# A change to a kernel

A Trainium2 kernel in Tile. Each change is traced through the code before it is run; then its result is given, and at the end why.

## The inputs

From the reference program:

~~~python
D_MODEL = 2048
BATCH = 1
SEQ = 256
DEPTH = 1
D_MIX = D_MODEL
HEAD_DIM = 64
NSA_HEADS = 16
NSA_KV_GROUPS = 2
NSA_REP = NSA_HEADS // NSA_KV_GROUPS
NSA_WIDTH = NSA_HEADS * HEAD_DIM
KV_WIDTH = NSA_KV_GROUPS * HEAD_DIM
CMP_BLOCK = 32
CMP_STRIDE = 16
CMP_HIDDEN = 256
SEL_BLOCK = 64
SEL_TOPK = 16
WINDOW = 512
Q_BLOCK = 128
FORCED_SCORE = 1.0e4
SSM_WIDTH = D_MIX - NSA_WIDTH
SSM_HEADDIM = 64
SSM_HEADS = SSM_WIDTH // SSM_HEADDIM
SSM_GROUPS = 4
SSM_REP = SSM_HEADS // SSM_GROUPS
SSM_STATE = 128
CONV_WIDTH = 4
CHUNK = 256
XBC_WIDTH = SSM_WIDTH + 2 * SSM_GROUPS * SSM_STATE
ROPE_THETA = 500000.0
ROT_DIM = HEAD_DIM // 4
N_EXPERT_GROUPS = 4
EXPERTS_PER_GROUP = 8
N_EXPERTS = N_EXPERT_GROUPS * EXPERTS_PER_GROUP
EXPERT_TOPK = 2
D_EXPERT = 512
MOE_BLOCK = 128
DEEPNORM_ALPHA = (2 * DEPTH) ** 0.25
DEEPNORM_BETA = (8 * DEPTH) ** -0.25
NORM_EPS = 1e-5
PROJ_WIDTHS = (NSA_WIDTH, 6 * KV_WIDTH, 3 * NSA_HEADS, SSM_WIDTH, XBC_WIDTH, SSM_HEADS)
~~~

The reference program's inputs, by name, type and shape:

~~~text
x: float32 [1, 256, 2048]
positions: int32 [1, 256]
w_in: float32 [1, 2048, 4928]
cmp_k_pe: float32 [1, 32, 64]
cmp_k_w1: float32 [1, 2048, 256]
cmp_k_b1: float32 [1, 256]
cmp_k_w2: float32 [1, 256, 64]
cmp_v_pe: float32 [1, 32, 64]
cmp_v_w1: float32 [1, 2048, 256]
cmp_v_b1: float32 [1, 256]
cmp_v_w2: float32 [1, 256, 64]
conv_w: float32 [1, 4, 1, 2048]
conv_b: float32 [1, 2048]
dt_bias: float32 [1, 16]
a_log: float32 [1, 16]
d_skip: float32 [1, 16]
ssm_norm_w: float32 [1, 1024]
w_out: float32 [1, 2048, 2048]
ln1_g: float32 [1, 2048]
ln1_b: float32 [1, 2048]
w_router_group: float32 [1, 2048, 4]
b_router_group: float32 [1, 4]
w_router_expert: float32 [1, 2048, 32]
b_router_expert: float32 [1, 32]
w_gate: float32 [1, 32, 2048, 512]
w_up: float32 [1, 32, 2048, 512]
w_down: float32 [1, 32, 512, 2048]
ln2_g: float32 [1, 2048]
ln2_b: float32 [1, 2048]
~~~

## The kernel

This version passes the check below. Parts that the changes do not touch are left out, as marked.

~~~python
import math
from contextlib import ExitStack
import numpy as np
import concourse.bass as bass
import concourse.tile as tile
from concourse import mybir
from concourse._compat import with_exitstack
F32 = mybir.dt.float32
F32R = mybir.dt.float32r
BF16 = mybir.dt.bfloat16
I32 = mybir.dt.int32
AF = mybir.ActivationFunctionType
OP = mybir.AluOpType
X = mybir.AxisListType.X
PSUM = bass.MemoryType.PSUM
P = 128
T = 256
D = 2048
KT = D // P
NEG = -1.0e30
ALPHA = 2.0 ** 0.25
# ... lines 22 to 25 left out
TWO_PI_2 = float(np.float32(2 * math.pi - 6.28125))
TWO_PI_3 = float(np.float32(2 * math.pi - 6.28125 - float(np.float32(2 * math.pi - 6.28125))))
MAGIC = 12582912.0
NE = 32
CAP = 64
FE = 512
# ... lines 32 to 35 left out
QS = (14, 15)
KS = 16
YN_HI, YN_LO = 17, 18
XBC = (19, 20)
XTOK = (19, 20)
EARLY, CMP = 16, 19
CW1 = ((14, 15), (17, 18))
KHL, QHL = 20, (17, 20)
DXS, U2, ZS = 14, 15, 16
# ... lines 45 to 52 stand in the diff
def block_kernel(ctx: ExitStack, tc: tile.TileContext, I: dict, out: bass.AP):
    nc = tc.nc
    pe, dve, act, pool = nc.tensor, nc.vector, nc.scalar, nc.gpsimd
    consts = ctx.enter_context(tc.tile_pool(name="consts", bufs=1))
    big = ctx.enter_context(tc.tile_pool(name="big", bufs=1))
    ps = ctx.enter_context(tc.tile_pool(name="ps", bufs=1, space=PSUM))
    ctx.enter_context(tc.manual_schedule())
# ... lines 60 to 66 stand in the diff
    w_in, w_out = I["w_in"][0], I["w_out"][0]
    x_tok = [slot(XTOK[a], f"xtok{a}") for a in range(2)]
    def load_x(c):
        for a in range(2):
            nc.sync.dma_start(x_tok[a][:, c * 512:(c + 1) * 512], I["x"][0][a * P:(a + 1) * P, c * 512:(c + 1) * 512])
    early = slot(EARLY, "early")
    w_gd = early[:, :KT * 64].rearrange("p (k c) -> p k c", c=64)
    ident = consts.tile([P, P], F32, name="ident")
    dve.memset(ident, 1.0)
    pool.affine_select(ident, ident, pattern=[[1, P]], compare_op=OP.is_equal, fill=0.0, base=0,
                       channel_multiplier=-1)
    fctx = ExitStack()
# ... lines 79 to 84 stand in the diff
    nc.scalar.dma_start(pos_i, I["positions"][0].rearrange("(a p) -> p a", p=P))
    posc_i = fr.tile([16, 1], I32, name="posc_i")
    dve.memset(posc_i, 0)
    pa = I["positions"]
    nc.scalar.dma_start(posc_i[0:15, :], bass.AP(tensor=pa.tensor, offset=pa.offset + 31, ap=[[16, 15], [1, 1]]))
    dtb = fr.tile([P, 16], F32, name="dtb")
    nega = fr.tile([P, 16], F32, name="nega")
    dsk = fr.tile([P, 16], F32, name="dsk")
    cw2v = fr.tile([P, 2, 64], F32, name="cw2v")
    off, at = {}, 0
    for n, r in rows:
        off[n] = at
        at += r
    def load_gd(c):
        r = slice(512 * c, 512 * (c + 1))
        nc.sync.dma_start(w_gd[:, 4 * c:4 * c + 4, 0:48], w_in[r, 1792:1840].rearrange("(k p) c -> p k c", p=P))
        nc.sync.dma_start(w_gd[:, 4 * c:4 * c + 4, 48:64], w_in[r, 4912:4928].rearrange("(k p) c -> p k c", p=P))
    def load_small():
# ... lines 103 to 108 stand in the diff
        nc.gpsimd.dma_start(cw2v, I["cmp_v_w2"][0].rearrange("(k p) c -> p k c", p=P))
        nc.gpsimd.dma_start(ln1[:, 0], I["ln1_g"][0].rearrange("(p k) -> p k", p=P))
        nc.gpsimd.dma_start(ln1[:, 1], I["ln1_b"][0].rearrange("(p k) -> p k", p=P))
    identb = consts.tile([P, P], BF16, name="identb")
    identr = consts.tile([P, P], F32R, name="identr")
    maskb = consts.tile([P, P], BF16, name="maskb")
    dve.memset(maskb, 0.0)
    pool.affine_select(maskb, maskb, pattern=[[-1, P]], compare_op=OP.is_ge, fill=NEG, base=0,
                       channel_multiplier=1)
    sel = consts.tile([P, 2, 64], F32, name="sel")
    dve.memset(sel, 1.0)
    for j in range(2):
        pool.affine_select(sel[:, j], sel[:, j], pattern=[[-2, 64]], compare_op=OP.is_equal, fill=0.0, base=-j,
                           channel_multiplier=1)
    tri = consts.tile([P, T], F32, name="tri")
    dve.memset(tri, 1.0)
    pool.affine_select(tri, tri, pattern=[[1, T]], compare_op=OP.is_ge, fill=0.0, base=0,
                       channel_multiplier=-1)
    cm01 = consts.tile([P, 2, 16], F32, name="cm01")
    dve.memset(cm01, 1.0)
    pool.affine_select(cm01, cm01, pattern=[[P, 2], [-16, 16]], compare_op=OP.is_ge, fill=0.0, base=-31,
                       channel_multiplier=1)
    blockm = consts.tile([P, 8], F32, name="blockm")
    dve.memset(blockm, 1.0)
    pool.affine_select(blockm, blockm, pattern=[[-16, 8]], compare_op=OP.is_ge, fill=0.0, base=0,
                       channel_multiplier=1)
    pool.affine_select(blockm, blockm, pattern=[[16, 8]], compare_op=OP.is_ge, fill=0.0, base=15,
                       channel_multiplier=-1)
    oh2 = early[:64, 1408:1440].rearrange("p (j c) -> p j c", j=2)
    dve.memset(oh2, 1.0)
    for j in range(2):
        pool.affine_select(oh2[:, j], oh2[:, j], pattern=[[-1, 16]], compare_op=OP.is_equal, fill=0.0, base=-32 * j,
                           channel_multiplier=1)
    psel2 = early[:, 1280:1408].rearrange("p (j v c) -> p j v c", j=2, v=2)
    dve.memset(psel2, 1.0)
    for j in range(2):
        pool.affine_select(psel2[:, j], psel2[:, j], pattern=[[-64, 2], [-1, 32]], compare_op=OP.is_equal, fill=0.0,
                           base=-32 * j, channel_multiplier=1)
    psel = consts.tile([P, 2, 32], F32, name="psel")
    dve.tensor_add(psel, psel2[:, 0], psel2[:, 1])
    ones = consts.tile([P, P], F32, name="ones")
    dve.memset(ones, 1.0)
    onesb = consts.tile([P, P], BF16, name="onesb")
    dve.memset(onesb, 1.0)
    strictb = consts.tile([P, P], BF16, name="strictb")
    dve.memset(strictb, 1.0)
    pool.affine_select(strictb, strictb, pattern=[[1, P]], compare_op=OP.is_gt, fill=0.0, base=0,
                       channel_multiplier=-1)
# ... lines 157 to 163 stand in the diff
    pool.iota(bi, pattern=[[1, 8]], base=0, channel_multiplier=0, allow_small_or_imprecise_dtypes=True)
    ln1 = consts.tile([P, 2, KT], F32, name="ln1")
    dve.tensor_copy(identb, ident)
    dve.tensor_copy(identr, ident)
    cmneg = consts.tile([P, 2, 16], F32, name="cmneg")
    dve.tensor_scalar(cmneg, cm01, -1.0, -NEG, op0=OP.add, op1=OP.mult)
    ohr = consts.tile([64, 16], F32R, name="ohr")
    dve.tensor_add(ohr, oh2[:, 0], oh2[:, 1])
    chunks = [("a", 1024, 320), ("kv", 1280, 512), ("q0", 0, 512), ("q1", 512, 512)]
# ... lines 173 to 177 left out
    def load(i):
# ... lines 179 to 181 left out
        src = w_out if n[0] == "o" else w_in
# ... lines 183 to 205 left out
    xh = [slot(XT_HI[h], f"xh{h}", F32R).rearrange("p (k t) -> p k t", t=T) for h in range(2)]
    xl = [slot(XT_LO[h], f"xl{h}", F32R).rearrange("p (k t) -> p k t", t=T) for h in range(2)]
    def x_t(c):
        for a in range(2):
            pt = bank("t", "p_xt")
            for k in range(4):
                pe.transpose(pt[:, k * P:(k + 1) * P], x_tok[a][:, (4 * c + k) * P:(4 * c + k + 1) * P], ident)
            ptv = pt.rearrange("p (k t) -> p k t", k=4)
            k0 = 4 * (c % 2)
            hi = xh[c // 2][:, k0:k0 + 4, a * P:(a + 1) * P]
            act.copy(hi, ptv)
            dve.tensor_tensor(xl[c // 2][:, k0:k0 + 4, a * P:(a + 1) * P], ptv, f(hi), op=OP.subtract)
    cw1 = []
    def load_cw1():
        for kv, sl in enumerate(CW1):
            src = I["cmp_k_w1" if kv == 0 else "cmp_v_w1"][0].rearrange("(k p) c -> p k c", p=P)
            tl = [slot(s, "cw1").rearrange("p (k c) -> p k c", c=256) for s in sl]
# ... lines 223 to 235 stand in the diff
        ang = fr.tile([n, cols, 2, 8], F32, name=name + "_ang")
        for j in range(8):
            dve.tensor_scalar(ang[:, :, :, j], pf.to_broadcast([n, cols, 2]), float(INV_FREQ[j]), None, op0=OP.mult)
        k = fr.tile([n, cols, 2, 8], F32, name=name + "_k")
        dve.tensor_scalar(k[:, :, 0], ang[:, :, 0], 1.0 / (2 * math.pi), 0.25, op0=OP.mult, op1=OP.add)
        dve.tensor_scalar(k[:, :, 1], ang[:, :, 1], 1.0 / (2 * math.pi), None, op0=OP.mult)
        dve.tensor_scalar(k, k, MAGIC, None, op0=OP.add)
        dve.tensor_scalar(k, k, -MAGIC, None, op0=OP.add)
        kf = k.rearrange("p a b c -> p (a b c)")
        af = ang.rearrange("p a b c -> p (a b c)")
        for c in (TWO_PI_1, TWO_PI_2, TWO_PI_3):
            dve.scalar_tensor_tensor(af, kf, -c, af, op0=OP.mult, op1=OP.add)
        dve.tensor_scalar(ang[:, :, 0], ang[:, :, 0], math.pi / 2, None, op0=OP.add)
        dve.tensor_scalar(ang, ang, 3.1415925, -3.1415925, op0=OP.min, op1=OP.max)
        act.activation(tab, ang, AF.Sin)
    def rope(dst, src, cos, sin, tmp):
        x1, x2 = src[..., 0:8], src[..., 8:16]
        dve.tensor_mul(tmp[..., 0:8], x2, sin)
        dve.tensor_mul(tmp[..., 8:16], x1, sin)
# ... lines 255 to 262 left out
    def mm(i):
# ... lines 264 to 271 left out
        if n[0] in "xz":
            for j in range(4):
                dst = pb[j // 2][:, (j % 2) * T:(j % 2 + 1) * T]
                s = slice(j * P, (j + 1) * P)
                for k in range(4):
                    kt = 4 * k4 + k
                    pe.matmul(dst, hi[:, k, s], xk(xh, kt), start=(first and k == 0 and j % 2 == 0), stop=False,
                              skip_group_check=True)
                    pe.matmul(dst, hi[:, k, s], xk(xl, kt), start=False, stop=False, skip_group_check=True)
                    pe.matmul(dst, lo[:, k, s], xk(xh, kt), start=False, stop=(last and k == 3),
                              skip_group_check=True)
        else:
            for a in range(2):
                s = slice(a * P, (a + 1) * P)
                dst = pb[a][:, :w]
# ... lines 287 to 305 left out
    acc = {}
    stats = {}
    def evac(n):
# ... lines 309 to 318 left out
        elif n == "kv":
            for a in range(2):
# ... lines 321 to 327 left out
                tmp = wk.tile([P, 2, 2, 16], F32, name="krt", tag="qrt")
# ... lines 329 to 336 left out
        elif n[0] == "q":
            for a in range(2):
# ... lines 339 to 343 left out
                tmp = wk.tile([P, 8, 16], F32, name="qrt")
                src = wk.tile([P, 8, 16], F32, name="qrs")
# ... lines 346 to 351 left out
        elif n[0] == "x":
# ... lines 353 to 357 left out
            for b in range(2):
                cts = [4 * q4 + 2 * b + j for j in range(2)]
                src = [pb[b][:, j * T:(j + 1) * T] for j in range(2)]
                dst = [xbc[q4 // 2][:, ct % 8] for ct in cts]
# ... lines 362 to 387 left out
        act.activation(gf, gf, AF.Exp, scale=-1.0)
# ... lines 389 to 394 left out
        act.activation(dneg, dneg, AF.Ln, bias=1.0)
# ... lines 396 to 411 left out
        zero = wk.tile([64, T], F32, name="zero", tag="w1")
# ... lines 413 to 450 left out
        pt = bank("t", "p_hidt")
# ... lines 452 to 537 left out
    def cmp_probs_t(g):
        pt = bank("t", "p_pct")
# ... lines 540 to 543 left out
    PR, PT = {}, {}
    def scores(h):
        g, hh = h // 8, h % 8
        pr = wk.tile([P, 2, 2, T], F32, name="pr")
        nm = wk.tile([P, 2, 2], F32, name="nm")
# ... lines 549 to 567 left out
    def probs_t(h):
        pr = PR.pop(h)
        PT[h] = wk.tile([P, 2, 384], F32, name="pT")
        for y in range(2):
            pt = bank("t", "p_pt")[:, :384]
# ... lines 573 to 576 left out
    def heads_out(hp):
# ... lines 578 to 589 left out
        pe.matmul(po, vcb[g][:, 2 * hq:2 * hq + 2].rearrange("p h d -> p (h d)"), pcT[g], start=False, stop=True,
                  skip_group_check=True)
# ... lines 592 to 598 left out
    def xs_t(j, a):
# ... lines 600 to 602 left out
        pt = bank("t", "p_xs")
# ... lines 604 to 630 left out
    def heads_y(i):
        dc, dxs, u2 = ssm.pop(("dc", i)), ssm["dxs"], ssm["u2"]
        py = bank("o", "p_y")[:, :T]
        for u in range(2):
            pe.matmul(py[64 * u:64 * u + 64, :], dxs[:, 0, 2 * i + u], dc[:, u, :T], start=True, stop=False,
                      skip_group_check=True)
        for u in range(2):
            pe.matmul(py[64 * u:64 * u + 64, P:], dxs[:, 1, 2 * i + u], dc[:, u, T:], start=False, stop=True,
                      skip_group_check=True)
# ... lines 640 to 650 left out
    def group_norm(g):
        u2 = ssm["u2"]
        if g == 0:
            yh["1"] = slot(YS_HI, "ys_hi", F32R).rearrange("p (c t) -> p c t", t=T)
            yl["1"] = slot(YS_LO, "ys_lo", F32R).rearrange("p (c t) -> p c t", t=T)
        sq = wk.tile([P, 2, T], F32, name="sq", tag="w2")
        act.activation(sq, u2[:, 2 * g:2 * g + 2], AF.Square)
        pv = bank("t", "p_var")[:, :T]
        for n in range(2):
            pe.matmul(pv, ones, sq[:, n], start=(n == 0), stop=(n == 1))
        rs = wk.tile([P, T], F32, name="rs", tag="w1")
        act.activation(rs, pv, AF.Sqrt, scale=1.0 / 256.0, bias=epsc)
        dve.reciprocal(rs, rs)
        nw0 = off["ssm_norm_w"]
        for i in (2 * g, 2 * g + 1):
            dve.scalar_tensor_tensor(u2[:, i], u2[:, i], pcol[:, nw0 + i:nw0 + i + 1], rs, op0=OP.mult, op1=OP.mult)
            act.copy(yh["1"][:, i], u2[:, i])
            dve.tensor_tensor(yl["1"][:, i], u2[:, i], f(yh["1"][:, i]), op=OP.subtract)
    def reload_x():
        for a in range(2):
# ... lines 671 to 676 stand in the diff
    at_piece(0, x_t, 1)
    at_piece(1, x_t, 2)
    at_piece(2, x_t, 3)
    at_piece(2, load_cw1)
    at_piece(2, rope_table, cs, pos_i, P, 2, "cs")
    at_piece(3, rope_table, csc, posc_i, 16, 1, "csc")
    at_piece(3, params)
    at_piece(4, cmp_blocks, 0)
    at_piece(5, cmp_blocks, 1)
    at_piece(5, gates_dt)
    at_piece(8, cmp_hidden)
    at_piece(9, cmp_gelu)
    at_piece(9, keys_t, 0)
    at_piece(9, cmp_values_rep, 0)
    at_piece(10, cmp_keys)
    at_piece(10, cmp_values, 0)
    at_piece(11, keys_t, 1)
    at_piece(11, cmp_keys_t)
    at_piece(11, decay_sums)
# ... lines 696 to 700 left out
    at_piece(19, queries_t, 1, 1)
    at_piece(20, cmp_scores, 1)
    at_piece(24, cmp_values_rep, 1)
    for h in range(16):
        at_piece(16 + h, probs_t, h)
        if h % 2:
            at_piece(17 + h, heads_out, h // 2)
    at_piece(25, cmp_values, 1)
    at_piece(25, cmp_probs_t, 1)
    for h in range(16):
        at_piece(14 + h, scores, h)
    at_piece(32, xbc_silu)
    for j in range(2):
        for a in range(2):
            at_piece(33 + j, xs_t, j, a)
    for i in range(8):
        at_piece(34 + i, decays, i)
        at_piece(36 + i, heads_y, i)
    at_piece(39, reload_x)
# ... lines 720 to 725 stand in the diff
    load_small()
    for i in range(NP):
        split(i + 2)
# ... lines 729 to 870 stand in the diff
            for u in range(2):
# ... lines 872 to 894 stand in the diff
            for u in range(2):
                s = slice(64 * u, 64 * u + 64)
                dve.tensor_scalar(S[:, a, s], S[:, a, s], wt[:, a, 2 * pr + u:2 * pr + u + 1], None, op0=OP.mult)
        pt = bank("o", "p_sw")[:, :T]
        for a in range(2):
            pe.transpose(pt[:, a * P:(a + 1) * P], S[:, a], ident)
# ... lines 901 to 933 stand in the diff
                tl = [ring["tiles"].pop((nm, 2 * pr + u, q)) for u in range(2)]
                for k in range(4):
                    kk = 4 * q + k
# ... lines 937 to 951 stand in the diff
        aT = mw.tile([P, 4, P], F32, name="aT")
        act.copy(aT, pt.rearrange("p (q s) -> p q s", q=4))
        late = None
        for c in range(4):
            tl = [ring["tiles"].pop(("d", 2 * pr + u, c)) for u in range(2)]
            py = bank("acc", "p_dn")
            for q in range(4):
# ... lines 959 to 1003 stand in the diff
        e = nc.values_load(tabi[0:1, bass.ds(b, 1)], engines=[mybir.EngineType.SP], min_val=0, max_val=NE - 1)
        indb = ov.tile([P, NE], F32, name="indb")
        dve.tensor_copy(indb, ind[:, bass.ds(b, 1), :].rearrange("p o e -> p (o e)"))
        baseb = ov.tile([P, 1], F32, name="baseb")
        dve.tensor_copy(baseb, base[:, bass.ds(b, 1)])
        S = ov.tile([P, 2, P], F32, name="oS", tag="S")
        rs = ov.tile([P, 2, 2], F32, name="ors")
        for a in range(2):
            t1 = ov.tile([P, NE], F32, name="ot1")
            dve.tensor_mul(t1, R[:, a], indb)
            dve.reduce_sum(rs[:, a, 0:1], t1, axis=X)
            dve.tensor_sub(rs[:, a, 0:1], rs[:, a, 0:1], baseb)
# ... lines 1016 to 1023 stand in the diff
        for a in range(2):
            pe.transpose(pt[:, a * P:(a + 1) * P], S[:, a], ident)
        swT = ov.tile([P, T], F32, name="oswT", tag="swT")
        act.copy(swT, pt)
        pg, pu = bank("s", "p_gate"), bank("s", "p_up")
# ... lines 1029 to 1035 stand in the diff
                for k in range(4):
                    kk = 4 * q + k
                    pe.matmul(pp, xg[:, kk], t[:, k], start=(kk == 0), stop=(kk == KT - 1))
        am = ov.tile([P, FE], F32, name="oam", tag="am")
        act.activation(am, pg, AF.Silu)
        dve.tensor_mul(am, am, pu)
        pt = bank("o", "p_at")
        for q in range(4):
            pe.transpose(pt[:, q * P:(q + 1) * P], am[:, q::4], ident)
# ... lines 1045 to 1070 stand in the diff
_INS = ['x', 'positions', 'w_in', 'cmp_k_pe', 'cmp_k_w1', 'cmp_k_b1', 'cmp_k_w2', 'cmp_v_pe', 'cmp_v_w1',
        'cmp_v_b1', 'cmp_v_w2', 'conv_w', 'conv_b', 'dt_bias', 'a_log', 'd_skip', 'ssm_norm_w', 'w_out', 'ln1_g',
        'ln1_b', 'w_router_group', 'b_router_group', 'w_router_expert', 'b_router_expert', 'w_gate', 'w_up',
        'w_down', 'ln2_g', 'ln2_b']
def kernel(**inputs):
    import concourse.bacc as bacc
    from concourse.bass_utils import run_bass_kernel_spmd
    nc = bacc.Bacc("TRN2", target_bir_lowering=False, num_devices=1)
    arrays, aps = {}, {}
# ... lines 1080 to 1088 left out
~~~

## The check

Each version is built for the chip and then run in the instruction-level simulator with its race detector on. The run must end, and the outputs must be finite and agree with the reference within bounds. A version can fail by a data race, a semaphore race, a deadlock, NaN or inf, wrong values, a read of memory that it has not written, or a refusal by the build. The simulator fills memory that was never written with NaN and refuses most reads of bytes that still belong to an earlier tile. Tile gives a tile its slot at its first write; tiles of one tag take their slots in the order in which the code first writes them, while other ready work may be reordered; a deadlock over slots is found when the kernel is built.

## Change 1, to the kernel above

~~~diff
--- before.py
+++ after.py
@@ -45,8 +45,10 @@
 YS_HI, YS_LO = 10, 11
 ACC = (12, 13)
 HP = (17, 18)
-XGS = (19, 20)
-RING = (14, 15, 16, 0, 1, 2, 3, 4, 5, 6, 7, 8, 9, 10, 11)
+RT = 19
+XGS = 19
+RING = (20, 14, 16, 15, 21, 22, 0, 1, 2, 3, 8, 9, 4, 5, 6, 7, 10, 11)
+OVER = (4, 5, 6, 7)
 def bcast_rows(ap, n=P):
     return bass.AP(tensor=ap.tensor, offset=ap.offset, ap=[[0, n]] + [list(d) for d in ap.ap])
 @with_exitstack
@@ -60,7 +62,10 @@
     BANKS = {"acc": 3, "s": 2, "t": 2, "o": 1}
     def bank(tag, name, dt=F32):
         return ps.tile([P, 512], dt, name=name, tag=tag, bufs=BANKS[tag])
+    extra = {}
     def slot(i, name, dt=F32):
+        if i > 20:
+            return extra[0].tile([P, 2048], dt, name=name, tag=f"s{i}")
         return big.tile([P, 2048], dt, name=name, tag=f"s{i}")
     def f(ap):
         return ap.bitcast(F32)
@@ -79,6 +84,7 @@
     fr = fctx.enter_context(tc.tile_pool(name="front", bufs=1))
     wk = fctx.enter_context(tc.tile_pool(name="fwork", bufs=2))
     prm = early[:124, 1024:1152]
+    prm2 = early[:32, 1440:1568]
     rows = [("conv_w", 64), ("conv_b", 16), ("ssm_norm_w", 8), ("cmp_k_b1", 2), ("cmp_v_b1", 2),
             ("cmp_k_pe", 16), ("cmp_v_pe", 16)]
     pos_i = fr.tile([P, 2], I32, name="pos_i")
@@ -103,6 +109,8 @@
         for n, r in rows:
             a = I[n]
             nc.sync.dma_start(prm[off[n]:off[n] + r, :], bass.AP(tensor=a.tensor, offset=a.offset, ap=[[P, r], [1, P]]))
+        for j, n in enumerate(("ln1_g", "ln1_b")):
+            nc.gpsimd.dma_start(prm2[16 * j:16 * j + 16, :], I[n][0].rearrange("(k p) -> k p", p=P))
         nc.gpsimd.dma_start(dtb, bcast_rows(I["dt_bias"][0]))
         nc.gpsimd.dma_start(nega, bcast_rows(I["a_log"][0]))
         nc.gpsimd.dma_start(dsk, bcast_rows(I["d_skip"][0]))
@@ -157,7 +165,7 @@
     epsc = consts.tile([P, 1], F32, name="epsc")
     dve.memset(epsc, EPS)
     slots = consts.tile([P, P], F32, name="slots")
-    pool.iota(slots, pattern=[[1, P]], base=0, channel_multiplier=0, allow_small_or_imprecise_dtypes=True)
+    pool.iota(slots, pattern=[[1, P]], base=1, channel_multiplier=0, allow_small_or_imprecise_dtypes=True)
     desc = consts.tile([P, NE], F32, name="desc")
     pool.iota(desc, pattern=[[-1, NE]], base=NE, channel_multiplier=0, allow_small_or_imprecise_dtypes=True)
     bi = consts.tile([P, 8], F32, name="bi")
@@ -223,13 +231,14 @@
             for h in range(2):
                 nc.sync.dma_start(tl[h], src[:, 8 * h:8 * h + 8])
             cw1.append(tl)
-    pcol = fr.tile([P, 124], F32, name="pcol")
+    pcol = fr.tile([P, 156], F32, name="pcol")
     cs = fr.tile([P, 2, 2, 8], F32, name="cs")
     csc = fr.tile([16, 1, 2, 8], F32, name="csc")
     def params():
         p_prm = bank("t", "p_prm")
         pe.transpose(p_prm[:, :124], prm, ident[:124, :124])
-        dve.tensor_copy(pcol, p_prm[:, :124])
+        pe.transpose(p_prm[:, 124:156], prm2, ident[:32, :32])
+        dve.tensor_copy(pcol, p_prm[:, :156])
     def rope_table(tab, pos, n, cols, name):
         pf = fr.tile([n, cols, 1], F32, name=name + "_pf")
         dve.tensor_copy(pf[:, :, 0], pos)
@@ -671,6 +680,40 @@
             acc[a] = slot(ACC[a], f"acc{a}")
             nc.gpsimd.dma_start(acc[a], I["x"][0][a * P:(a + 1) * P])
             stats[a] = consts.tile([P, 4, 6], F32, name=f"st{a}")
+    rt = {}
+    def load_router():
+        t = slot(RT, "rt")
+        rt["w"] = t[:, :576].rearrange("p (k c) -> p k c", c=36)
+        rt["at"] = [t[:, 576 + 512 * j:1088 + 512 * j].rearrange("p (k t) -> p k t", k=4) for j in range(2)]
+        rt["bw"] = t[:, 1600:1672].rearrange("p (v c) -> p v c", v=2)
+        rt["cw"] = t[:, 1672:1744].rearrange("p (v c) -> p v c", v=2)
+        rt["b"] = t[:, 1744:1780]
+        nc.gpsimd.dma_start(rt["w"][:, :, 0:4], I["w_router_group"][0].rearrange("(k p) c -> p k c", p=P))
+        nc.gpsimd.dma_start(rt["w"][:, :, 4:36], I["w_router_expert"][0].rearrange("(k p) c -> p k c", p=P))
+        nc.gpsimd.dma_start(rt["b"][:, 0:4], bcast_rows(I["b_router_group"][0]))
+        nc.gpsimd.dma_start(rt["b"][:, 4:36], bcast_rows(I["b_router_expert"][0]))
+    def router_weights():
+        tmp = slot(RT + 1, "rtt")[:, :576].rearrange("p (k c) -> p k c", c=36)
+        dve.tensor_tensor(tmp, rt["w"], pcol[:, 140:156, None].to_broadcast([P, KT, 36]), op=OP.mult)
+        dve.tensor_reduce(rt["bw"][:, 1], tmp.rearrange("p k c -> p c k"), axis=X, op=OP.add)
+        dve.tensor_tensor(rt["w"], rt["w"], pcol[:, 124:140, None].to_broadcast([P, KT, 36]), op=OP.mult)
+        dve.tensor_reduce(rt["bw"][:, 0], rt["w"].rearrange("p k c -> p c k"), axis=X, op=OP.add)
+    def router_sums():
+        pw = bank("t", "p_rw")[:, :72]
+        pe.matmul(pw, ones, rt["bw"].rearrange("p v c -> p (v c)"), start=True, stop=True)
+        dve.tensor_scalar(rt["cw"][:, 0], pw[:, :36], -1.0, None, op0=OP.mult)
+        dve.tensor_tensor(rt["cw"][:, 1], pw[:, 36:], rt["b"], op=OP.add)
+    def sums_t(c, a):
+        pt = bank("t", "p_at")
+        for k in range(4):
+            pe.transpose(pt[:, k * P:(k + 1) * P], acc[a][:, c * 512 + k * P:c * 512 + (k + 1) * P], ident)
+        (dve.tensor_copy if a else act.copy)(rt["at"][a], pt.rearrange("p (k t) -> p k t", k=4))
+    def router(c, a):
+        if c == 0 and a == 0:
+            rt["lg"] = bank("s", "p_lg")[:, :72].rearrange("p (a c) -> p a c", a=2)
+        for k in range(4):
+            pe.matmul(rt["lg"][:, a], rt["at"][a][:, k], rt["w"][:, 4 * c + k],
+                      start=(c == 0 and k == 0 and a == 0), stop=(c == 3 and k == 3), skip_group_check=True)
     fill = {}
     def at_piece(i, fn, *args):
         fill.setdefault(i, []).append((fn, args))
@@ -720,6 +763,38 @@
     at_piece(43, z_silu)
     for g in range(4):
         at_piece(44 + g, group_norm, g)
+    at_piece(45, load_router)
+    at_piece(49, router_weights)
+    at_piece(50, router_sums)
+    for c in range(3):
+        for a in range(2):
+            at_piece(50 + 2 * c, sums_t, c, a)
+            at_piece(51 + 2 * c, router, c, a)
+    wgate, wup, wdown = I["w_gate"][0], I["w_up"][0], I["w_down"][0]
+    items = []
+    for pr in range(NE // 2):
+        for nm, src in (("g", wgate), ("u", wup)):
+            items += [(nm, src, 2 * pr + u, q) for q in range(4) for u in range(2)]
+        items += [("d", wdown, 2 * pr + u, c) for c in range(4) for u in range(2)]
+    items += [("row", "ln2_g"), ("row", "ln2_b")]
+    ring = {"next": 0, "tiles": {}}
+    def ring_load(n=1):
+        for i in range(ring["next"], min(ring["next"] + n, len(items))):
+            it = items[i]
+            t = slot(RING[i % len(RING)], "w" + it[0])
+            if it[0] == "row":
+                nc.sync.dma_start(t, bcast_rows(I[it[1]][0]))
+                ring["tiles"][it] = t
+                continue
+            nm, src, e, q = it
+            if nm == "d":
+                t = t.rearrange("p (f d) -> p f d", f=4)
+                nc.sync.dma_start(t, src[e].rearrange("(p f) d -> p f d", p=P)[:, :, q * 512:(q + 1) * 512])
+            else:
+                nc.sync.dma_start(t, src[e].rearrange("(p q k) f -> p q (k f)", p=P, q=4)[:, q])
+                t = t.rearrange("p (k f) -> p k f", f=FE)
+            ring["tiles"][nm, e, q] = t
+        ring["next"] += n
     x_t(0)
     split(0)
     split(1)
@@ -729,142 +804,106 @@
         mm(i)
         for fn, args in fill.get(i, []):
             fn(*args)
-    fctx.close()
-    wgate, wup, wdown = I["w_gate"][0], I["w_up"][0], I["w_down"][0]
-    items = []
-    for pr in range(NE // 2):
-        for nm, src in (("g", wgate), ("u", wup)):
-            items += [(nm, src, 2 * pr + u, q) for q in range(4) for u in range(2)]
-        items += [("d", wdown, 2 * pr + u, c) for c in range(4) for u in range(2)]
-    items[10:10] = [("row", "ln1_g"), ("row", "ln1_b")]
-    items += [("row", "ln2_g"), ("row", "ln2_b")]
-    ring = {"next": 0, "tiles": {}}
-    def ring_load():
-        i = ring["next"]
-        if i >= len(items):
-            return
-        ring["next"] = i + 1
-        it = items[i]
-        t = slot(RING[i % len(RING)], "w" + it[0])
-        if it[0] == "row":
-            nc.sync.dma_start(t, bcast_rows(I[it[1]][0]))
-            ring["tiles"][it] = t
-            return
-        nm, src, e, q = it
-        if nm == "d":
-            t = t.rearrange("p (f d) -> p f d", f=4)
-            nc.sync.dma_start(t, src[e].rearrange("(p f) d -> p f d", p=P)[:, :, q * 512:(q + 1) * 512])
-        else:
-            nc.sync.dma_start(t, src[e].rearrange("(p q k) f -> p q (k f)", p=P, q=4)[:, q])
-            t = t.rearrange("p (k f) -> p k f", f=FE)
-        ring["tiles"][nm, e, q] = t
-    for _ in range(len(RING)):
-        ring_load()
-    hpm = {}
-    gb1 = [ring["tiles"].pop(("row", n)) for n in ("ln1_g", "ln1_b")]
+        if i == 50:
+            fctx.close()
+            extra[0] = ctx.enter_context(tc.tile_pool(name="extra", bufs=1))
+            mo = ctx.enter_context(tc.tile_pool(name="moe", bufs=1))
+            mw = ctx.enter_context(tc.tile_pool(name="mwork", bufs=1))
+            gb1 = mo.tile([8, 512], F32, name="gb1")
+            for j, n in enumerate(("ln1_g", "ln1_b")):
+                nc.gpsimd.dma_start(gb1[4 * j:4 * j + 4], I[n][0].rearrange("(c d) -> c d", c=4))
+            ring_load(4)
+        if i == 51:
+            ring_load(2)
+    ring_load(len(RING) - 6)
+    hpm = {a: slot(HP[a], f"hp{a}").rearrange("p (k q) -> p k q", q=P) for a in range(2)}
+    dve.tensor_scalar(gb1, gb1, ALPHA, None, op0=OP.mult)
     def norm_stats(a, st):
-        mv = mw.tile([P, 2], F32, name="mv")
+        mv = mo.tile([P, 2], F32, name=f"mv{a}")
         dve.bn_aggr(mv, st)
-        rstd = mw.tile([P, 1], F32, name="rstd")
+        rstd = mo.tile([P, 1], F32, name=f"rstd{a}")
         act.activation(rstd, mv[:, 1:2], AF.Sqrt, bias=epsc)
         dve.reciprocal(rstd, rstd)
         return mv, rstd
-    fin_stats = stats
-    mo = ctx.enter_context(tc.tile_pool(name="moe", bufs=1))
-    mw = ctx.enter_context(tc.tile_pool(name="mwork", bufs=2))
-    w_r = mo.tile([P, KT, 36], F32, name="w_r")
-    b_r = mo.tile([P, 36], F32, name="b_r")
-    nc.gpsimd.dma_start(w_r[:, :, 0:4], I["w_router_group"][0].rearrange("(p k) c -> p k c", p=P))
-    nc.gpsimd.dma_start(w_r[:, :, 4:36], I["w_router_expert"][0].rearrange("(p k) c -> p k c", p=P))
-    nc.gpsimd.dma_start(b_r[:, 0:4], bcast_rows(I["b_router_group"][0]))
-    nc.gpsimd.dma_start(b_r[:, 4:36], bcast_rows(I["b_router_expert"][0]))
     lg = mo.tile([P, 2, 36], F32, name="lg")
-    rsel = mo.tile([P, 36], F32, name="rsel")
-    dve.tensor_add(rsel, ident[:, 0:36], ident[:, 64:100])
-    lgT = mo.tile([P, T], F32, name="lgT")
-    dve.memset(lgT, 0.0)
+    ms = []
     for a in range(2):
-        hpm[a] = slot(HP[a], f"hp{a}").rearrange("p (k q) -> p k q", q=P)
-        mv, rstd = norm_stats(a, fin_stats[a])
-        for c in range(4):
-            dve.tensor_scalar(hpm[a][:, 4 * c:4 * c + 4].rearrange("p k q -> p q k"),
-                              acc[a].rearrange("p (q k) -> p q k", k=KT)[:, :, 4 * c:4 * c + 4],
-                              mv[:, 0:1], rstd, op0=OP.subtract, op1=OP.mult)
-    plg = bank("s", "p_lg")[:, :T]
-    hts = []
-    def h_t(j):
-        pt = bank("acc" if j % 2 else "t", "p_ht").rearrange("p (k t) -> p k t", k=2)
-        for k in range(2):
-            for a in range(2):
-                pe.transpose(pt[:, k, a * P:(a + 1) * P], hpm[a][:, 2 * j + k], ident)
-        hT = mw.tile([P, 2, T], F32, name="hT", bufs=3)
-        kk = 2 * j
-        act.activation(hT[:, 0], pt[:, 0], AF.Identity, scale=ln1[:, 0, kk:kk + 1], bias=ln1[:, 1, kk:kk + 1])
-        dve.tensor_scalar(hT[:, 1], pt[:, 1], ln1[:, 0, kk + 1:kk + 2], ln1[:, 1, kk + 1:kk + 2], op0=OP.mult, op1=OP.add)
-        hts.append(hT)
-    def router(j):
-        for k in range(2):
-            pe.matmul(plg[64 * k:64 * k + 36], w_r[:, 2 * j + k], hts[j][:, k], start=(j == 0), stop=(j == 7),
-                      skip_group_check=True)
-    for j in range(10):
-        if j < 8:
-            h_t(j)
-        if j >= 2:
-            router(j - 2)
-    for k in range(2):
-        (act.copy if k else dve.tensor_copy)(lgT[64 * k:64 * k + 36], plg[64 * k:64 * k + 36])
-    plt = bank("s", "p_lt")[:, :72].rearrange("p (a c) -> p a c", a=2)
+        sums_t(3, a)
+        router(3, a)
+        ms.append(norm_stats(a, stats[a]))
     for a in range(2):
-        pe.matmul(plt[:, a], lgT[:, a * P:(a + 1) * P], rsel, start=True, stop=True)
-    dve.tensor_tensor(lg, plt, b_r[:, None, :].to_broadcast([P, 2, 36]), op=OP.add)
+        mv, rstd = ms[a]
+        dve.scalar_tensor_tensor(lg[:, a], rt["cw"][:, 0], mv[:, 0:1], rt["lg"][:, a], op0=OP.mult, op1=OP.add)
+    for a in range(2):
+        mv, rstd = ms[a]
+        dve.scalar_tensor_tensor(lg[:, a], lg[:, a], rstd, rt["cw"][:, 1], op0=OP.mult, op1=OP.add)
+    mv, rstd = ms[0]
+    for c in range(4):
+        pool.tensor_scalar(hpm[0][:, 4 * c:4 * c + 4].rearrange("p k q -> p q k"),
+                           acc[0].rearrange("p (q k) -> p q k", k=KT)[:, :, 4 * c:4 * c + 4],
+                           mv[:, 0:1], rstd, op0=OP.subtract, op1=OP.mult)
+    mv, rstd = ms[1]
+    nmr = mo.tile([P, 1], F32, name="nmr")
+    pool.tensor_scalar(nmr, mv[:, 0:1], -1.0, rstd, op0=OP.mult, op1=OP.mult)
+    for c in range(4):
+        act.activation(hpm[1][:, 4 * c:4 * c + 4].rearrange("p k q -> p q k"),
+                       acc[1].rearrange("p (q k) -> p q k", k=KT)[:, :, 4 * c:4 * c + 4], AF.Identity, scale=rstd,
+                       bias=nmr)
+    RES = {}
+    def res_rows(j, tag="acc"):
+        RES[j] = bank(tag, "p_row")
+        pe.matmul(RES[j], ident[:8, j:j + 1].to_broadcast([8, P]), gb1, start=True, stop=True)
+    def residual(j):
+        p = RES.pop(j)
+        c = j % 4
+        for a in range(2):
+            s = slice(512 * c, 512 * c + 512)
+            if j < 4:
+                dve.tensor_tensor(acc[a][:, s].rearrange("p (q k) -> p q k", k=KT),
+                                  hpm[a].rearrange("p k q -> p q k")[:, 32 * c:32 * c + 32],
+                                  p.rearrange("p (q k) -> p q k", k=KT), op=OP.mult)
+            else:
+                dve.tensor_tensor(acc[a][:, s], acc[a][:, s], p, op=OP.add)
+    for j in range(3):
+        res_rows(j)
     def small_t(name, shape, dt_=F32):
         return mo.tile([P] + list(shape), dt_, name=name)
-    def first_max(vals, n, name):
-        m = small_t(name + "_m", [2])
-        dve.reduce_max(m, vals, axis=X)
-        oh = small_t(name + "_oh", [2, n])
-        dve.tensor_tensor(oh, vals, m[:, :, None].to_broadcast([P, 2, n]), op=OP.is_equal)
-        dve.tensor_tensor(oh, oh, desc[:, None, :n].to_broadcast([P, 2, n]), op=OP.mult)
-        fm = small_t(name + "_f", [2])
-        dve.reduce_max(fm, oh, axis=X)
-        dve.tensor_tensor(oh, oh, fm[:, :, None].to_broadcast([P, 2, n]), op=OP.is_equal)
-        return m, oh
-    mg, ohg = first_max(lg[:, :, 0:4], 4, "grp")
-    eg = small_t("eg", [2, 4])
-    dve.tensor_tensor(eg, lg[:, :, 0:4], mg[:, :, None].to_broadcast([P, 2, 4]), op=OP.subtract)
-    act.activation(eg, eg, AF.Exp)
-    dve.tensor_scalar(ohg, ohg, -1.0, -NEG, op0=OP.add, op1=OP.mult)
+    mg = small_t("mg", [2])
+    dve.reduce_max(mg, lg[:, :, 0:4], axis=X)
+    key4 = small_t("key4", [2, 4])
+    for a in range(2):
+        dve.scalar_tensor_tensor(key4[:, a], lg[:, a, 0:4], mg[:, a:a + 1], desc[:, :4], op0=OP.is_equal, op1=OP.mult)
+    kg = small_t("kg", [2])
+    dve.reduce_max(kg, key4, axis=X)
+    dve.tensor_tensor(key4, key4, kg[:, :, None].to_broadcast([P, 2, 4]), op=OP.not_equal)
     el = small_t("el", [2, NE])
     for a in range(2):
-        dve.tensor_tensor(el[:, a].rearrange("p (g e) -> p g e", g=4), lg[:, a, 4:36].rearrange("p (g e) -> p g e", g=4),
-                          ohg[:, a, :, None].to_broadcast([P, 4, 8]), op=OP.add)
-    m1, oh1 = first_max(el, NE, "top1")
-    dve.scalar_tensor_tensor(el.rearrange("p a e -> p (a e)"), oh1.rearrange("p a e -> p (a e)"), 4 * NEG,
-                             el.rearrange("p a e -> p (a e)"), op0=OP.mult, op1=OP.add)
-    m2, oh2_ = first_max(el, NE, "top2")
-    M = small_t("M", [2, NE])
+        dve.scalar_tensor_tensor(el[:, a].rearrange("p (g e) -> p g e", g=4), key4[:, a, :, None].to_broadcast([P, 4, 8]),
+                                 NEG, lg[:, a, 4:36].rearrange("p (g e) -> p g e", g=4), op0=OP.mult, op1=OP.add)
+    top = small_t("top", [2, 8])
+    key = small_t("key", [2, NE])
+    above = small_t("above", [2, NE])
+    topk = small_t("topk", [2, 8])
     Mb = small_t("Mb", [2, NE], BF16)
-    dve.tensor_add(Mb, oh1, oh2_)
-    dve.tensor_add(M, oh1, oh2_)
+    for a in range(2):
+        dve.max(top[:, a], el[:, a])
+    for a in range(2):
+        dve.scalar_tensor_tensor(key[:, a], el[:, a], top[:, a, 1:2], desc, op0=OP.is_ge, op1=OP.mult)
+        dve.tensor_scalar(above[:, a], el[:, a], top[:, a, 1:2], 64.0, op0=OP.is_gt, op1=OP.mult)
+    dve.tensor_add(key, key, above)
+    for a in range(2):
+        dve.max(topk[:, a], key[:, a])
+    for a in range(2):
+        dve.tensor_scalar(Mb[:, a], key[:, a], topk[:, a, 1:2], None, op0=OP.is_ge)
     prk = bank("s", "p_rk")[:, :96].rearrange("p (a e) -> p a e", a=3)
     pe.matmul(prk[:, 0], strictb, Mb[:, 0], start=True, stop=True)
     pe.matmul(prk[:, 1], onesb, Mb[:, 0], start=True, stop=False)
     pe.matmul(prk[:, 1], strictb, Mb[:, 1], start=False, stop=True)
     pe.matmul(prk[:, 2], onesb, Mb[:, 0], start=True, stop=False)
     pe.matmul(prk[:, 2], onesb, Mb[:, 1], start=False, stop=True)
-    gg = small_t("gg", [2])
-    dve.reduce_sum(gg, eg, axis=X)
-    dve.reciprocal(gg, gg)
-    r2 = small_t("r2", [2])
-    dve.tensor_sub(r2, m2, m1)
-    act.activation(r2, r2, AF.Exp)
     R = small_t("R", [2, NE])
-    dve.scalar_tensor_tensor(R, prk[:, 0:2], 1.0, M, op0=OP.add, op1=OP.mult)
-    dve.tensor_scalar(R, R, -1.0, None, op0=OP.add)
-    cnt = small_t("cnt", [NE])
-    dve.tensor_copy(cnt, prk[:, 2])
-    wt = small_t("wt", [2, NE])
-    XG, SEL, SW = {}, {}, {}
+    dve.scalar_tensor_tensor(R, prk[:, 0:2], 1.0, Mb, op0=OP.add, op1=OP.mult)
+    SEL, SW = {}, {}
     def one_hots(pr):
         S = mw.tile([P, 2, P], F32, name="S")
         for a in range(2):
@@ -872,23 +911,19 @@
                 dve.tensor_scalar(S[:, a, 64 * u:64 * u + 64], slots[:, :CAP], R[:, a, 2 * pr + u:2 * pr + u + 1], None,
                                   op0=OP.is_equal)
         SEL[pr] = S
-    def gather(dst, S, act_every=2):
-        for c in range(4):
-            pg = bank("t", "p_g")
-            for k in range(4):
-                for a in range(2):
-                    pe.matmul(pg[:, k * P:(k + 1) * P], hpm[a][:, 4 * c + k], S[:, a], start=(a == 0), stop=(a == 1))
-            for k in range(4):
-                kk = 4 * c + k
-                if k % 2:
-                    act.activation(dst[:, kk], pg[:, k * P:(k + 1) * P], AF.Identity, scale=ln1[:, 0, kk:kk + 1],
-                                   bias=ln1[:, 1, kk:kk + 1])
-                else:
-                    dve.tensor_scalar(dst[:, kk], pg[:, k * P:(k + 1) * P], ln1[:, 0, kk:kk + 1],
-                                      ln1[:, 1, kk:kk + 1], op0=OP.mult, op1=OP.add)
-    def gather_pair(pr):
-        XG[pr] = slot(XGS[pr % 2], "xg").rearrange("p (k s) -> p k s", s=P)
-        gather(XG[pr], SEL[pr])
+    def gather(dst, S, c):
+        pg = bank("t", "p_g")
+        for k in range(4):
+            for a in range(2):
+                pe.matmul(pg[:, k * P:(k + 1) * P], hpm[a][:, 4 * c + k], S[:, a], start=(a == 0), stop=(a == 1))
+        for k in range(4):
+            kk = 4 * c + k
+            if k % 2:
+                act.activation(dst[:, kk], pg[:, k * P:(k + 1) * P], AF.Identity, scale=ln1[:, 0, kk:kk + 1],
+                               bias=ln1[:, 1, kk:kk + 1])
+            else:
+                dve.tensor_scalar(dst[:, kk], pg[:, k * P:(k + 1) * P], ln1[:, 0, kk:kk + 1],
+                                  ln1[:, 1, kk:kk + 1], op0=OP.mult, op1=OP.add)
     def weights_t(pr):
         S = SEL.pop(pr)
         for a in range(2):
@@ -901,33 +936,73 @@
         swT = mw.tile([P, T], F32, name="swT")
         act.copy(swT, pt)
         SW[pr] = swT
-    def combine(swT, ys, c):
+    def combine(swT, ys, c, fin=None):
         s = slice(c * 512, (c + 1) * 512)
         for a in range(2):
             pc = bank("acc", "p_co")
             pe.matmul(pc, swT[:, a * P:(a + 1) * P], ys, start=True, stop=True)
             dve.tensor_add(acc[a][:, s], acc[a][:, s], pc)
+            if fin:
+                dve.bn_stats(fin[a][:, c], acc[a][:, s])
+    wt = small_t("wt", [2, NE])
+    cnt = small_t("cnt", [NE])
+    def weights():
+        eg = small_t("eg", [2, 4])
+        dve.tensor_tensor(eg, lg[:, :, 0:4], mg[:, :, None].to_broadcast([P, 2, 4]), op=OP.subtract)
+        act.activation(eg, eg, AF.Exp)
+        r2 = small_t("r2", [2])
+        dve.tensor_sub(r2, top[:, :, 1], top[:, :, 0])
+        act.activation(r2, r2, AF.Exp)
+        gg = small_t("gg", [2])
+        dve.reduce_sum(gg, eg, axis=X)
+        wa = small_t("wa", [2])
+        dve.tensor_scalar(wa, r2, 1.0, None, op0=OP.add)
+        dve.tensor_mul(wa, wa, gg)
+        dve.reciprocal(wa, wa)
+        wb = small_t("wb", [2])
+        dve.tensor_mul(wb, wa, r2)
+        dve.tensor_sub(wa, wa, wb)
+        for a in range(2):
+            dve.tensor_scalar(wt[:, a], el[:, a], top[:, a, 0:1], wa[:, a:a + 1], op0=OP.is_equal, op1=OP.mult)
+            dve.scalar_tensor_tensor(wt[:, a], wt[:, a], wb[:, a:a + 1], Mb[:, a], op0=OP.add, op1=OP.mult)
+    tabi = small_t("tabi", [9], I32)
+    ind = small_t("ind", [8, NE])
+    base = small_t("base", [8])
+    def block_table():
+        nb = small_t("nb", [NE])
+        nb2 = small_t("nb2", [NE])
+        dve.tensor_scalar(nb, cnt, float(CAP) + 0.5, None, op0=OP.is_gt)
+        dve.tensor_scalar(nb2, cnt, float(CAP + P) + 0.5, None, op0=OP.is_gt)
+        dve.tensor_add(nb, nb, nb2)
+        dve.memset(nb2, 0.0)
+        end = small_t("end", [NE])
+        dve.tensor_tensor_scan(end, nb, nb2, 0.0, op0=OP.add, op1=OP.add)
+        beg = small_t("beg", [NE])
+        dve.tensor_sub(beg, end, nb)
+        tmp = small_t("indt", [8, NE])
+        bib = bi[:, :, None].to_broadcast([P, 8, NE])
+        dve.tensor_tensor(ind, beg[:, None, :].to_broadcast([P, 8, NE]), bib, op=OP.is_le)
+        dve.tensor_tensor(tmp, end[:, None, :].to_broadcast([P, 8, NE]), bib, op=OP.is_gt)
+        dve.tensor_mul(ind, ind, tmp)
+        tab = small_t("tab", [9])
+        dve.tensor_tensor(tmp, ind, desc[:, None, :].to_broadcast([P, 8, NE]), op=OP.mult)
+        dve.reduce_max(tab[:, 0:8], tmp, axis=X)
+        dve.tensor_scalar(tab[:, 0:8], tab[:, 0:8], -1.0, float(NE), op0=OP.mult, op1=OP.add)
+        dve.tensor_scalar(tab[:, 0:8], tab[:, 0:8], float(NE - 1), None, op0=OP.min)
+        dve.tensor_copy(tab[:, 8:9], end[:, NE - 1:NE])
+        dve.tensor_copy(tabi, tab)
+        dve.tensor_tensor(tmp, ind, beg[:, None, :].to_broadcast([P, 8, NE]), op=OP.mult)
+        dve.reduce_sum(base, tmp, axis=X)
+        dve.tensor_sub(base, bi, base)
+        dve.tensor_scalar(base, base, float(P), float(CAP), op0=OP.mult, op1=OP.add)
+    st2 = {a: mo.tile([P, 4, 6], F32, name=f"st2{a}") for a in range(2)}
     one_hots(0)
-    gather_pair(0)
-    wa = small_t("wa", [2])
-    dve.tensor_scalar(wa, r2, 1.0, None, op0=OP.add)
-    dve.reciprocal(wa, wa)
-    dve.tensor_mul(wa, wa, gg)
-    wb = small_t("wb", [2])
-    dve.tensor_mul(wb, wa, r2)
-    dve.tensor_tensor(oh1, oh1, wa[:, :, None].to_broadcast([P, 2, NE]), op=OP.mult)
-    dve.tensor_tensor(oh2_, oh2_, wb[:, :, None].to_broadcast([P, 2, NE]), op=OP.mult)
-    dve.tensor_add(wt, oh1, oh2_)
-    for t in gb1:
-        act.activation(t, t, AF.Copy, scale=ALPHA)
-    for a in range(2):
-        v = acc[a].rearrange("p (q k) -> p q k", k=KT)
-        pool.tensor_tensor(v, hpm[a].rearrange("p k q -> p q k"), gb1[0].rearrange("p (q k) -> p q k", k=KT), op=OP.mult)
-        pool.tensor_tensor(acc[a], acc[a], gb1[1], op=OP.add)
-    ring_load()
-    ring_load()
+    dve.tensor_copy(cnt, prk[:, 2])
+    xg = slot(XGS, "xg").rearrange("p (k s) -> p k s", s=P)
+    gather(xg, SEL[0], 0)
+    gather(xg, SEL[0], 1)
+    LASTP = NE // 2 - 1
     for pr in range(NE // 2):
-        xg = XG.pop(pr)
         pg, pu = bank("s", "p_gate"), bank("s", "p_up")
         for nm, pp in (("g", pg), ("u", pu)):
             for q in range(4):
@@ -937,15 +1012,29 @@
                     for u in range(2):
                         pe.matmul(pp[64 * u:64 * u + 64, :], xg[:, kk, 64 * u:64 * u + 64], tl[u][:, k],
                                   start=(kk == 0), stop=(kk == KT - 1), skip_group_check=True)
-                ring_load()
-                ring_load()
+                ring_load(2)
+                if pr == 0 and nm == "g" and q < 2:
+                    gather(xg, SEL[0], q + 2)
+                if pr == 0 and nm == "u":
+                    residual(q)
+                    res_rows(3 if q == 0 else q + 3)
+        if pr == 0:
+            weights()
+            block_table()
+            residual(4)
+            residual(5)
+            residual(6)
+            res_rows(7)
+            residual(7)
         am = mw.tile([P, FE], F32, name="am")
         act.activation(am, pg, AF.Silu)
         dve.tensor_mul(am, am, pu)
         weights_t(pr)
-        if pr + 1 < NE // 2:
+        if pr < LASTP:
             one_hots(pr + 1)
-            gather_pair(pr + 1)
+            xg = slot(XGS, "xg").rearrange("p (k s) -> p k s", s=P)
+            for c in range(4):
+                gather(xg, SEL[pr + 1], c)
         pt = bank("o", "p_at")
         for q in range(4):
             pe.transpose(pt[:, q * P:(q + 1) * P], am[:, q::4], ident)
@@ -959,45 +1048,14 @@
                 for u in range(2):
                     pe.matmul(py[64 * u:64 * u + 64, :], aT[:, q, 64 * u:64 * u + 64], tl[u][:, q], start=(q == 0),
                               stop=(q == 3), skip_group_check=True)
-            ring_load()
-            ring_load()
-            ys = mw.tile([P, 512], F32, name="ys")
+            ring_load(2)
+            ys = mw.tile([P, 512], F32, name="ys", bufs=2)
             act.copy(ys, py)
             if late:
                 combine(*late)
-            late = (SW[pr], ys, c)
+            late = (SW[pr], ys, c, st2 if pr == LASTP else None)
         combine(*late)
         SW.pop(pr)
-    nb = small_t("nb", [NE])
-    nb2 = small_t("nb2", [NE])
-    dve.tensor_scalar(nb, cnt, float(CAP) + 0.5, None, op0=OP.is_gt)
-    dve.tensor_scalar(nb2, cnt, float(CAP + P) + 0.5, None, op0=OP.is_gt)
-    dve.tensor_add(nb, nb, nb2)
-    zero = small_t("zero", [NE])
-    dve.memset(zero, 0.0)
-    end = small_t("end", [NE])
-    dve.tensor_tensor_scan(end, nb, zero, 0.0, op0=OP.add, op1=OP.add)
-    beg = small_t("beg", [NE])
-    dve.tensor_sub(beg, end, nb)
-    ind = small_t("ind", [8, NE])
-    tmp = small_t("indt", [8, NE])
-    bib = bi[:, :, None].to_broadcast([P, 8, NE])
-    dve.tensor_tensor(ind, beg[:, None, :].to_broadcast([P, 8, NE]), bib, op=OP.is_le)
-    dve.tensor_tensor(tmp, end[:, None, :].to_broadcast([P, 8, NE]), bib, op=OP.is_gt)
-    dve.tensor_mul(ind, ind, tmp)
-    tab = small_t("tab", [9])
-    dve.tensor_tensor(tmp, ind, desc[:, None, :].to_broadcast([P, 8, NE]), op=OP.mult)
-    dve.reduce_max(tab[:, 0:8], tmp, axis=X)
-    dve.tensor_scalar(tab[:, 0:8], tab[:, 0:8], -1.0, float(NE), op0=OP.mult, op1=OP.add)
-    dve.tensor_scalar(tab[:, 0:8], tab[:, 0:8], float(NE - 1), None, op0=OP.min)
-    dve.tensor_copy(tab[:, 8:9], end[:, NE - 1:NE])
-    tabi = small_t("tabi", [9], I32)
-    dve.tensor_copy(tabi, tab)
-    base = small_t("base", [8])
-    dve.tensor_tensor(tmp, ind, beg[:, None, :].to_broadcast([P, 8, NE]), op=OP.mult)
-    dve.reduce_sum(base, tmp, axis=X)
-    dve.tensor_sub(base, bi, base)
-    dve.tensor_scalar(base, base, float(P), float(CAP), op0=OP.mult, op1=OP.add)
     nblk = nc.values_load(tabi[0:1, 8:9], min_val=0, max_val=NBLK)
     ov = mw
     with tc.For_i(0, nblk, 1) as b:
@@ -1016,8 +1074,9 @@
             dve.tensor_mul(t1, wt[:, a], indb)
             dve.reduce_sum(rs[:, a, 1:2], t1, axis=X)
             dve.tensor_scalar(S[:, a], slots, rs[:, a, 0:1], None, op0=OP.is_equal)
-        xg = slot(XGS[0], "oxg").rearrange("p (k s) -> p k s", s=P)
-        gather(xg, S)
+        xg = slot(XGS, "oxg").rearrange("p (k s) -> p k s", s=P)
+        for c in range(4):
+            gather(xg, S, c)
         for a in range(2):
             dve.tensor_scalar(S[:, a], S[:, a], rs[:, a, 1:2], None, op0=OP.mult)
         pt = bank("o", "p_sw")[:, :T]
@@ -1029,7 +1088,7 @@
         n = 0
         for src, pp in ((wgate, pg), (wup, pu)):
             for q in range(4):
-                t = slot(n % 4, "w_o")
+                t = slot(OVER[n % 4], "w_o")
                 n += 1
                 nc.sync.dma_start(t, src[bass.ds(e, 1)].rearrange("o (p q k) f -> p (o q) (k f)", p=P, q=4)[:, q])
                 t = t.rearrange("p (k f) -> p k f", f=FE)
@@ -1045,26 +1104,24 @@
         aT = ov.tile([P, 4, P], F32, name="oaT", tag="aT")
         act.copy(aT, pt.rearrange("p (q s) -> p q s", q=4))
         for c in range(4):
-            t = slot(n % 4, "w_o").rearrange("p (f d) -> p f d", f=4)
+            t = slot(OVER[n % 4], "w_o").rearrange("p (f d) -> p f d", f=4)
             n += 1
             nc.sync.dma_start(t, wdown[bass.ds(e, 1)].rearrange("o (p f) d -> p (o f) d", p=P)[:, :, c * 512:(c + 1) * 512])
             py = bank("acc", "p_dn")
             for q in range(4):
                 pe.matmul(py, aT[:, q], t[:, q], start=(q == 0), stop=(q == 3))
-            ys = ov.tile([P, 512], F32, name="oys", tag="ys")
+            ys = ov.tile([P, 512], F32, name="oys", tag="ys", bufs=2)
             act.copy(ys, py)
-            combine(swT, ys, c)
+            combine(swT, ys, c, st2)
     gb = [ring["tiles"].pop(("row", n)) for n in ("ln2_g", "ln2_b")]
+    ms = [norm_stats(a, st2[a]) for a in range(2)]
     for a in range(2):
-        st = mw.tile([P, 4, 6], F32, name="st")
-        for c in range(4):
-            dve.bn_stats(st[:, c], acc[a][:, c * 512:(c + 1) * 512])
-        mv, rstd = norm_stats(a, st)
-        nmr = mw.tile([P, 1], F32, name="nmr")
-        dve.scalar_tensor_tensor(nmr, mv[:, 0:1], -1.0, rstd, op0=OP.mult, op1=OP.mult)
+        mv, rstd = ms[a]
+        nm2 = mo.tile([P, 1], F32, name=f"nm2{a}")
+        dve.scalar_tensor_tensor(nm2, mv[:, 0:1], -1.0, rstd, op0=OP.mult, op1=OP.mult)
         for c in range(4):
             s = slice(c * 512, (c + 1) * 512)
-            act.activation(acc[a][:, s], acc[a][:, s], AF.Identity, scale=rstd, bias=nmr)
+            act.activation(acc[a][:, s], acc[a][:, s], AF.Identity, scale=rstd, bias=nm2)
             dve.tensor_mul(acc[a][:, s], acc[a][:, s], gb[0][:, s])
             (pool.tensor_tensor if c % 2 else dve.tensor_tensor)(acc[a][:, s], acc[a][:, s], gb[1][:, s], op=OP.add)
             nc.sync.dma_start(out[0][a * P:(a + 1) * P, s], acc[a][:, s])
~~~

### Trace

1. The diff by hunk.
- Constants: `RT = 19`, `XGS = 19`, an 18-entry `RING` with 21 and 22, `OVER`.
- `slot`: indices above 20 go to pool `extra`.
- Front: `prm2` in `early`, two DMAs in `load_small`, `pcol` 156 wide, a second transpose in `params`.
- `slots` iota starts at 1.
- New router helpers (slots 19 and 20, banks "t" and "s") at pieces 45 to 55; ring code moved up; `fctx` closed after piece 50.
- After the loop: logits by linearity, `hpm` on Pool and ACT, residual through "acc" banks, selection by `dve.max`, `R` without the -1.
- Pair loop: one `xg`, chunked gather, `weights` and `block_table` in pair 0; `mwork` at bufs=1; `st2` filled in `combine`.
- Overflow: `OVER`, `st2`; the tail uses `nm2`.

2. Does `prm2` overlap a neighbour in `early`? `w_gd` holds 0:1024, `prm` 1024:1152, `psel2` 1280:1408, `oh2` 1408:1440, `prm2` 1440:1568. It is disjoint. Two DMAs write partitions 0:16 and 16:32, all 32 that the transpose reads. Output columns 0:156 give 624 bytes in one bank. The second transpose clears bits only, which the Trainium skill's PSUM page separates from data, so the first 124 columns survive. `pcol[:, 124+k]` is `ln1_g[128k+p]`, and 140+k is `ln1_b`.

3. Router algebra. `w` is loaded as `(k p)`, and `sums_t` transposes `acc` columns `c*512+k*128`, so `w[:, 4*c+k]` matches. `router_weights` (49) forms the `ln1_b` products in `tmp` first, then scales `w` in place. `bw[:,1]` is the bias sum and `bw[:,0]` the gain sum. The ones matmul spreads both; `cw0` is minus the gain sum, `cw1` the bias sum plus `b`. The logits become (raw - mean*G)*rstd + cw1, the right LayerNorm expansion. Scaling precedes the first `router` at 51.

4. Accumulation in `p_lg`: token halves a=0 and a=1 share a bank and all quadrants. Only c=0, k=0, a=0 has `start`. The a=1 columns 36:72 then find clear bits and overwrite, the first of the two idioms the Trainium skill's PSUM page allows. "s" holds `p_lg`, then `p_rk`, then `p_gate`, `p_up`; the last reads (`lg`, `cnt`) stand before the gate matmuls, so no slot cycle arises.

5. Is `acc` chunk c complete at `sums_t(c)`? The order of the o pieces is left out; group norms at 44 to 47 and chunk 0 at 50, 1 at 52, 2 at 54 fit second halves running from 48 to 55. Chunk 3 is handled after the loop.

6. Does anything use front pools after closing? `pcol` is last read at 49 and `sq`, `rs` at 47. Whether the o evacuation uses `wk` is left out. `load_router`'s slot 19 is written at 45, after `heads_y` ends at 43; its last reader is the second `lg` instruction, before the first `gather` into `xg`. `rtt` in slot 20 is read at 49, before `ring_load(4)` at 50. Slots 14, 15, 16 had their last printed users by 47.

7. Ring: 6 + 12 = 18 loaded. Step m pops items 2m, 2m+1 and loads 18+2m, 19+2m into exactly those slots. First: 18, 19 into 20, 14. Middle, m=90: items 180, 181 are popped from indices 0, 1, and 198, 199 go there. Last: 386 items, with rows 384 and 385 at indices 6 and 7, that is slots 0 and 1. Would overflow overwrite them? `OVER = (4, 5, 6, 7)` keeps clear.

8. Space, in bytes per partition. big 21*8192 = 172032; extra 16384. Printed consts: 512+256+512+256+512+1024+128+32+256+512+256+256+32+512+128+32+128+128+64+192 = 5728. moe: gb1 2048, statistics 128, lg 288, nmr 32, mg/key4/kg 96, el/key/above/R/wt 1280, top/topk 128, Mb 128, cnt 128, five small ones 160, tabi/tab 128, ind/indt 2048, base 32, nb/nb2/end/beg 512, st2 192, nm2 64: 7392. mwork: S 1024, swT 1024, am 2048, aT 2048, ys 4096, loop tiles 320: 10560. Sum 212096, against about 208 KiB. It fits by about 700 bytes; any const on a left-out line eats into that.

9. Selection. `key4` after `not_equal` is 0 for the first maximal group and 1 elsewhere; times NEG it masks the others. Key for top 1 is 64+desc, for ties at second place desc. If the top two tie, `above` is 0 and the two largest desc values, the lowest indices, win. `Mb` has exactly two ones.

10. Slots. `R` is rank+1, or 0 when unselected; `slots` runs 1..128, the first 64 match ranks 0..63. In overflow R-64 is 1 for rank 64, and an unselected token gives -64 with no match. Consistent.

11. Weights: wa = 1/((1+r2)*sum), wb = wa*r2; (el==top)*(wa-wb)+wb, times `Mb`, yields wa and wb. `weights()` stands before `weights_t(0)`.

12. Residual banks: rows 0..2 fill "acc"; q=0 frees 0 and takes 3, then 4, 5, 6; afterwards 4, 5, 6 are consumed before 7. At most three are live. `p` is gb1 row j broadcast by one-hot columns of `ident`, K=8; `hpm` q-range 32c..32c+32 is features 512c onward. Each add has one PSUM input. All eight finish before the first `combine`.

13. Is `xg` chunk 2 written before use? Chunks 0 and 1 precede the loop; chunk 2 follows q=0, chunk 3 follows q=1. Yes. With bufs=1, `S(pr+1)` follows the transposes of `S(pr)`, and `swT(pr+1)` follows the last combine of pr. `ys` keeps 2: ys2 needs ys0's slot, whose combine was issued after ys1.

14. `st2`: in pair 15 all four chunks pass through `late` with `st2`, the final one after the loop over c; zero overflow blocks leave it complete, and each block refreshes all four.

15. Pool operands: `hpm[0]` and `nmr` read and write SBUF only, as the Trainium skill requires of GpSimd. The gain-row matmul's zero-step stationary operand is one start and step pattern; the Trainium skill does not forbid it, nor confirm it.

16. Weighing: no fault was followed to failure. The riskiest access is the late reuse of slots and front space from piece 50, closed by the last `pcol` read at `at_piece(49, router_weights)`; the margin of step 8 is about 700 bytes. The forecast is a pass, with a build refusal over space as the chief alternative.

Verdict before the run: it passes the check (chance of passing: 78 in 100).

### Result

The version passed the check.

## Why change 1 passed

A near version deadlocked:

~~~text
DeadlockException: Deadlock detected!
Tile p_up_4321 (needed by I-4396, InstMatmult from kernel.py::1012) is waiting for a slot of tag 's' of pool 'ps' (bufs=2); all of that tag's slots are held by p_gate_4320, p_rk_4273.
Tile wg_4404 (needed by I-4405, InstDMACopy from kernel.py::793) is waiting for a slot of tag 's2' of pool 'big' (bufs=1); all of that tag's slots are held by wu_4172.
If the tiles on a line above must be live at the same time, raise bufs= for their tag or give some of them another tag.
  line 1141, in kernel: with tile.TileContext(nc) as tc:
~~~

From that version to this one:

~~~diff
--- before.py
+++ after.py
@@ -49,4 +49,5 @@
 XGS = 19
 RING = (20, 14, 16, 15, 21, 22, 0, 1, 2, 3, 8, 9, 4, 5, 6, 7, 10, 11)
+OVER = (4, 5, 6, 7)
 def bcast_rows(ap, n=P):
     return bass.AP(tensor=ap.tensor, offset=ap.offset, ap=[[0, n]] + [list(d) for d in ap.ap])
@@ -947,5 +948,4 @@
     cnt = small_t("cnt", [NE])
     def weights():
-        dve.tensor_copy(cnt, prk[:, 2])
         eg = small_t("eg", [2, 4])
         dve.tensor_tensor(eg, lg[:, :, 0:4], mg[:, :, None].to_broadcast([P, 2, 4]), op=OP.subtract)
@@ -998,4 +998,5 @@
     st2 = {a: mo.tile([P, 4, 6], F32, name=f"st2{a}") for a in range(2)}
     one_hots(0)
+    dve.tensor_copy(cnt, prk[:, 2])
     xg = slot(XGS, "xg").rearrange("p (k s) -> p k s", s=P)
     gather(xg, SEL[0], 0)
@@ -1088,5 +1089,5 @@
         for src, pp in ((wgate, pg), (wup, pu)):
             for q in range(4):
-                t = slot(n % 4, "w_o")
+                t = slot(OVER[n % 4], "w_o")
                 n += 1
                 nc.sync.dma_start(t, src[bass.ds(e, 1)].rearrange("o (p q k) f -> p (o q) (k f)", p=P, q=4)[:, q])
@@ -1104,5 +1105,5 @@
         act.copy(aT, pt.rearrange("p (q s) -> p q s", q=4))
         for c in range(4):
-            t = slot(n % 4, "w_o").rearrange("p (f d) -> p f d", f=4)
+            t = slot(OVER[n % 4], "w_o").rearrange("p (f d) -> p f d", f=4)
             n += 1
             nc.sync.dma_start(t, wdown[bass.ds(e, 1)].rearrange("o (p f) d -> p (o f) d", p=P)[:, :, c * 512:(c + 1) * 512])
~~~

The place that breaks most easily is PSUM tag "s", with `BANKS = {"acc": 3, "s": 2, "t": 2, "o": 1}`. From the router to pair 0, four tiles pass through its two slots in order: `p_lg`, `p_rk`, `p_gate`, `p_up`. `p_gate` takes the slot that `p_lg` leaves, so `p_up` needs the slot of `p_rk`, which is free only after the last read of `prk`.

In this version that read, `dve.tensor_copy(cnt, prk[:, 2])`, stands right after `one_hots(0)`, before the pair loop. In the near version it was the first line of `weights()`, which is called under `if pr == 0:` after both the gate and the up matmuls. The up matmul then waited for a release placed behind it in the written order. The message says so: `p_up_4321` waits while `p_gate_4320` and `p_rk_4273` hold the tag.

The second line of the message is likely a consequence. Item 8, the first `wu` tile, and item 26, a `wg` tile of pair 1, both map to `RING[8]`, slot 2. Item 26 is loaded by the first `ring_load(2)` of the up loop, and `wu_4172` is released only by the blocked up matmuls.

The trace in hindsight. The forecast was right. Step 4 decided it: it lists the four "s" tiles and notes that the last reads, `lg` and `cnt`, stand before the gate matmuls. Step 16 names the reuse from piece 50 as riskiest, although the near run broke at the bank that step 4 had closed. The recount agrees: 386 items, 18 preloaded, rows at indices 6 and 7, and 5728, 7392 and 10560 bytes, 212096 in all. Steps 5 and 6 rest on left-out lines for the order of the o pieces and for `wk`; step 8 rests on unseen consts. The pass settles the space doubt for the build, and that the simulator accepts the broadcast stationary operand of step 15; for the chip, not run.

To carry over. When a PSUM evacuation is moved into a helper called later, list the tiles of that tag in first-write order against its `bufs`, and check that each one's last read stands before the first write of the tile that needs its slot.
